# A change to a kernel

A Trainium2 kernel in raw Bass for eight cores. Each change is traced through the code before it is run; then its result is given, and at the end why.

## The inputs

From the reference program:

~~~python
D_MODEL = 1024
BATCH = 8
SEQ = 2048
DEPTH = 4
N_MIXERS = 3
N_A_LAYERS = (DEPTH + 2) // 3
N_B_LAYERS = (DEPTH + 1) // 3
N_C_LAYERS = DEPTH // 3
A_CHUNK = 128
A_GROUPS = 8
A_WIDTH = 3 * D_MODEL
A_GROUP_DIM = A_WIDTH // A_GROUPS
B_WIDTH = D_MODEL
B_WINDOWS = (2, 4, 8, 16)
B_GROUPS = len(B_WINDOWS)
B_GROUP_DIM = B_WIDTH // B_GROUPS
C_WIDTH = D_MODEL
C_KERNEL = 31
MLP_HIDDEN = 4 * D_MODEL
EPS = 1e-6
kernel_name = "interleaved_gmlp_pool_conformer_trunk"
def setup_inputs(seed: int = 0) -> dict:
    key = jax.random.key(seed)
    ks = iter(jax.random.split(key, 32))
    def nrm(shape, scale):
        return jax.random.normal(next(ks), shape, jnp.float32) * scale
    def gain(shape, noise=0.05):
        return 1.0 + nrm(shape, noise)
    na, nb, nc = N_A_LAYERS, N_B_LAYERS, N_C_LAYERS
    return {
        "x": nrm((BATCH, SEQ, D_MODEL), 1.0),
        "norm_mix": gain((DEPTH, D_MODEL)),
        "norm_mlp": gain((DEPTH, D_MODEL)),
        "norm_final": gain((D_MODEL,)),
        "a_w_in": nrm((na, D_MODEL, 2 * A_WIDTH), D_MODEL ** -0.5),
        "a_b_in": nrm((na, 2 * A_WIDTH), 0.01),
        "a_vn_g": gain((na, A_WIDTH)),
        "a_vn_b": nrm((na, A_WIDTH), 0.01),
        "a_w_s": nrm((na, A_GROUPS, A_CHUNK, A_CHUNK), A_CHUNK ** -0.5),
        "a_b_s": gain((na, A_GROUPS, A_CHUNK), 0.1),
        "a_w_out": nrm((na, A_WIDTH, D_MODEL), A_WIDTH ** -0.5),
        "b_w_in": nrm((nb, D_MODEL, B_WIDTH), D_MODEL ** -0.5),
        "b_w_grp": nrm((nb, B_GROUPS, B_GROUP_DIM, B_GROUP_DIM), B_GROUP_DIM ** -0.5),
        "b_b_grp": nrm((nb, B_GROUPS, B_GROUP_DIM), 0.01),
        "b_scale": gain((nb, B_WIDTH), 0.1),
        "b_w_out": nrm((nb, B_WIDTH, D_MODEL), B_WIDTH ** -0.5),
        "c_w_in": nrm((nc, D_MODEL, 2 * C_WIDTH), D_MODEL ** -0.5),
        "c_w_dw": nrm((nc, C_KERNEL, C_WIDTH), C_KERNEL ** -0.5),
        "c_b_dw": nrm((nc, C_WIDTH), 0.01),
        "c_ln_g": gain((nc, C_WIDTH)),
        "c_ln_b": nrm((nc, C_WIDTH), 0.01),
        "c_w_out": nrm((nc, C_WIDTH, D_MODEL), C_WIDTH ** -0.5),
        "m_w1": nrm((DEPTH, D_MODEL, MLP_HIDDEN), D_MODEL ** -0.5),
        "m_w2": nrm((DEPTH, MLP_HIDDEN, D_MODEL), MLP_HIDDEN ** -0.5),
    }
~~~

## The kernel

This version passes the check below. Parts that the changes do not touch are left out, as marked.

~~~python
import numpy as np
from contextlib import ExitStack
import concourse.bass as bass
import concourse.mybir as mybir
from concourse.bass_utils import run_bass_kernel_spmd
F32 = mybir.dt.float32
BF16 = mybir.dt.bfloat16
AF = mybir.ActivationFunctionType
ALU = mybir.AluOpType
D = 1024
KC = 8
AW = 3072
ACJ = 24
HID = 4096
EPS = 1e-6
B_WINDOWS = (2, 4, 8, 16)
CK = 31
NSLOT = 5
NSQ = 5
SLOT_ELEMS = 4096
def _pvec_layout():
    cols = {}
    n = 0
    def add(name, ncols):
        nonlocal n
        cols[name] = n
        n += ncols
# ... lines 28 to 41 left out
PCOLS, NPCOL = _pvec_layout()
def _cols(v):
    v = np.asarray(v, dtype=np.float32).reshape(-1, 128)
    return np.ascontiguousarray(v.T)
def build_pvec(inp):
    pv = np.zeros((128, NPCOL), dtype=np.float32)
    def put(name, v):
        c = _cols(v)
        pv[:, PCOLS[name]:PCOLS[name] + c.shape[1]] = c
# ... lines 51 to 64 left out
def build_toep(w_dw):
    w = np.asarray(w_dw, dtype=np.float32).reshape(CK, 8, 4, 32)
    out = np.zeros((4, 32, 8, 2, 32, 32), dtype=np.float32)
    for t in range(32):
        for to in range(32):
            k0, k1 = CK - 1 - to + t, t - to - 2
            if 0 <= k0 < CK:
                out[:, t, :, 0, :, to] = w[k0].transpose(1, 0, 2)
            if 0 <= k1 < CK:
                out[:, t, :, 1, :, to] = w[k1].transpose(1, 0, 2)
    return np.ascontiguousarray(out.reshape(128, 8, 2 * 32 * 32))
def rows(w):
    *lead, k, f = w.shape
    n = len(lead)
    w = w.reshape(*lead, k // 128, 128, f // 512, 512)
    return w.transpose(*range(n), n + 2, n + 1, n, n + 3).reshape(*lead, f // 512, 128, k * 4)
def build_blocks(inp):
    f = {n: np.asarray(inp[n], dtype=np.float32) for n in DENSE}
    out = {n: rows(f[n]) for n in ("a_w_in", "b_w_in", "b_w_out", "c_w_in", "c_w_out", "m_w1")}
    out["m_w2"] = f["m_w2"].reshape(4, 8, 4, 128, D).transpose(0, 1, 3, 2, 4).reshape(4, 8, 128, 4096)
    out["a_w_out"] = f["a_w_out"].reshape(2, 2, 12, 128, 4, 256).transpose(0, 4, 1, 3, 2, 5).reshape(2, 4, 2, 128, 3072)
    out["b_w_grp"] = f["b_w_grp"].reshape(1, 4, 2, 128, 256).transpose(0, 3, 1, 2, 4).reshape(1, 128, 2048)
    return {n: np.ascontiguousarray(w) for n, w in out.items()}
class Marks:
    def __init__(self, sems):
        self.sems = sems
        self.at = {}
        self.count = {}
        self.silent = True
    def start(self, silent):
        self.silent = silent
        self.count = {}
    def up(self, sem, *keys, by=1):
        n = self.count.get(sem, 0) + by
        self.count[sem] = n
        for key in keys:
            if self.silent and key in self.at:
                raise ValueError(f"marked twice: {key}")
            self.at[key] = (sem, n)
        return self.sems[sem], by
class Silent:
    def __getattr__(self, name):
        return lambda *args, **kwargs: self
class Engine:
    def __init__(self, e, marks):
        self.e = e
        self.marks = marks
        self.seen = {}
    def wait_ge(self, key):
        if key is None or self.marks.silent:
            return
        sem, n = self.marks.at[key]
        if self.seen.get(sem, 0) < n:
            self.seen[sem] = n
            self.e.wait_ge(self.marks.sems[sem], n)
class Ring:
    def __init__(self, n):
        self.n = n
        self.of = {}
        self.restart()
    def restart(self):
        self.order = list(range(self.n))
        self.held = [None] * self.n
    def take(self, use, among=None):
        slot = next(s for s in self.order if among is None or s in among)
        self.order.remove(slot)
        self.order.append(slot)
        old, self.held[slot] = self.held[slot], use
        self.of[use] = slot
        return slot, old
NT = 4
UNITS = [(2 * q + e, 2 * p + j) for q in range(4) for p in range(2) for e in range(2) for j in range(2)]
S = 512 * NT
PHASES = ("a0", "m0", "b1", "m1", "c2", "m2", "a3", "m3")
def xv(l, fb=None):
    return 9 * l + (1 if fb is None else 2 + fb)
def build_program():
    nc = bass.Bass("TRN2", target_bir_lowering=False)
    es = ExitStack()
    dram = {}
    def din(name, shape):
        dram[name] = nc.dram_tensor(name, list(shape), F32, kind="ExternalInput").ap()
# ... lines 147 to 161 left out
    out_d = nc.dram_tensor("out", [D, S], F32, kind="ExternalOutput").ap()
    def sb(name, shape, dt, stack=es):
        return stack.enter_context(nc.sbuf_tensor(name, list(shape), dt))
# ... lines 165 to 171 left out
    sems = {n: es.enter_context(nc.semaphore(n)) for n in sem_names}
# ... lines 173 to 188 left out
    banks = [es.enter_context(nc.psum_tensor(f"bank{i}", [128, 512], F32)) for i in range(8)]
# ... lines 190 to 208 left out
    def f32_view(lo):
        return uTf[:, lo * 512:(lo + 4) * 512].bitcast(F32).rearrange("p (g t) -> p g t", g=8)
# ... lines 211 to 235 left out
    def xs(kc, tt):
        return xT[:, kc, tt * 512:(tt + 1) * 512]
    def slot(r, use):
        return r.of.get(use, 0) if mark.silent else r.of[use]
    def bank(use):
        return banks[slot(bank_ring, use)]
    def w_slot(use, a):
        s = ring[slot(w_ring, use)]
        return s[:].rearrange("p (a b) -> p a b", a=a)
    def c_acc(dc, tt):
        return c_low[:, tt, dc, :] if tt < 2 else c_up[:, dc, tt - 2, :]
    def mlp_free(l):
        return {0: ("s", l, 3, 23), 1: ("pooled", 3, 0), 2: ("cent", 1, 7)}[l % 3]
    def before(l, mlp):
        if mlp:
            return ("x", 7, 3, xv(l))
        return ("x", 7, 3, xv(l - 1, 7)) if l else None
    def pe_take(pe, use, among=None):
        i, old = bank_ring.take(use, among)
        if old is not None:
            pe.wait_ge(("drained", old))
        return banks[i]
    def pe_stat(pe, k):
        bk = pe_take(pe, ("stat", k))
        for kc in range(KC):
            pe.wait_ge(("sq", k, kc))
            keys = [("sq_taken", k, kc)] + ([("stat", k)] if kc == 7 else [])
            pe.e.matmul(bk[:], lhsT=onesm[:], rhs=sqb[slot(sq_ring, (k, kc))][:], start=(kc == 0), stop=(kc == 7)).then_inc(*up("stat_mm", *keys))
    def pe_stat_sum(pe, k):
        bk = pe_take(pe, ("stat", k))
        pe.wait_ge(("sum", k))
        pe.e.matmul(bk[:], lhsT=onesm[:], rhs=sqb[slot(sq_ring, (k, 7))][:], start=True, stop=True).then_inc(*up("stat_mm", ("sq_taken", k, 7), ("stat", k)))
    def pe_w1(pe, l, i):
        fb, tt = UNITS[i]
        for fc in range(4):
            bk = pe_take(pe, ("w1", l, i, fc))
            pe.wait_ge(("w", "w1", l, fb))
            pe.wait_ge(("mh", l, tt, 7))
            w = w_slot(("w1", l, fb), 8)
            for kc in range(KC):
                mm = pe.e.matmul(bk[:], lhsT=w[:, kc, fc * 128:(fc + 1) * 128], rhs=h_all[tt][:, kc, :],
                                 start=(kc == 0), stop=(kc == 7))
            keys = [("w1", l, i, fc)] + ([("w_used", ("w1", l, fb))] if tt == 3 and fc == 3 else [])
            mm.then_inc(*up("banks", *keys))
    def pe_w2(pe, l, i):
        fb, tt = UNITS[i]
        for dc in range(KC):
            bk = pe_take(pe, ("w2", l, i, dc))
            pe.wait_ge(("w", "w2", l, fb))
            pe.wait_ge(("aT", l, i, 3))
            w = w_slot(("w2", l, fb), 4)
            for fc in range(4):
                mm = pe.e.matmul(bk[:], lhsT=w[:, fc, dc * 128:(dc + 1) * 128], rhs=m_aT[i % 2][:, fc, :],
                                 start=(fc == 0), stop=(fc == 3))
            keys = [("w2", l, i, dc)] + ([("w_used", ("w2", l, fb))] if tt == 3 and dc == 7 else [])
            mm.then_inc(*up("banks", *keys))
    def pe_mlp(pe, l):
# ... lines 293 to 295 left out
        for i in range(32):
            if first <= i + 1 < 32:
                pe_w1(pe, l, i + 1)
            if i in (2, 3):
                pe_stat_sum(pe, ("m", l, i))
            if i in (29, 30):
                pe_stat_sum(pe, ("n", l + 1, i - 29) if l < 3 else ("f", 3, i - 29))
            pe_w2(pe, l, i)
        if l == 3:
            pe_stat(pe, ("f", 3, 2))
            pe_stat(pe, ("f", 3, 3))
    def pe_mixer_a(pe, l):
        def bias_rows():
            for vp in range(6):
                bk = pe_take(pe, ("bv", l, vp))
                pe.wait_ge(("bvr", l))
                pe.e.matmul(bk[:], lhsT=onesm[0:1, :], rhs=a_bvr[:, vp * 512:(vp + 1) * 512], start=True, stop=True).then_inc(*up("banks", ("bv", l, vp)))
        def v_part(tt):
            for vp in range(6):
                if tt == 0 and vp == 3:
                    for half in range(2):
                        bk = pe_take(pe, ("tr", l, half))
# ... lines 318 to 321 left out
                        tr.then_inc(*up("banks", ("tr", l, half)))
                if tt == 0 and vp == 5:
                    for half in range(2):
                        bk = pe_take(pe, ("rs", l, half))
# ... lines 326 to 337 left out
        def u_group(tt, cj):
            bk = pe_take(pe, ("u", l, tt, cj))
            pe.wait_ge(("w", "wu", l, tt, cj // 4))
            pe.wait_ge(("h", l, tt, 7))
            w = w_slot(("wu", l, tt, cj // 4), 8)
            for kc in range(KC):
                mm = pe.e.matmul(bk[:], lhsT=w[:, kc, cj % 4 * 128:(cj % 4 + 1) * 128], rhs=hTp[tt % 2][:, kc, :], start=(kc == 0), stop=(kc == 7))
            keys = [("u", l, tt, cj)] + ([("w_used", ("wu", l, tt, cj // 4))] if cj % 4 == 3 else [])
            mm.then_inc(*up("banks", *keys))
        def s_group(tt, cj):
            bk = pe_take(pe, ("s", l, tt, cj))
            pe.wait_ge(("wmb", l))
            pe.wait_ge(("vn", l, tt, 3))
            for c in range(4):
                mm = pe.e.matmul(bk[:, c * 128:(c + 1) * 128], lhsT=a_v[:, c, cj * 128:(cj + 1) * 128], rhs=a_wmb[:, cj // 3, :], start=True, stop=True)
            mm.then_inc(*up("banks", ("s", l, tt, cj)))
        def o_part(tt):
            for dc in range(KC):
# ... lines 356 to 364 left out
                mm.then_inc(*up("banks", *keys))
                if dc == 4 and tt + 2 < NT and (l == 0 or tt):
                    pe_stat_sum(pe, ("n", l, tt + 2))
                if tt == 3 and dc in (4, 6):
                    pe_stat_sum(pe, ("m", l, dc // 2 - 2))
        if l == 0:
            pe_stat(pe, ("n", l, 0))
        bias_rows()
        v_part(0)
        if l == 3:
            pe_stat_sum(pe, ("n", l, 2))
        for tt in range(NT):
            lag = 2 if tt else 8
            for cj in range(ACJ):
                u_group(tt, cj)
                if l == 0 and tt == 0 and cj == 19:
                    pe_stat_sum(pe, ("n", l, 1))
                if cj >= lag:
                    s_group(tt, cj - lag)
# ... lines 384 to 388 left out
    def pe_mixer_b(pe, l):
        def p_part(tt):
            for dc in range(KC):
# ... lines 392 to 399 left out
                if (tt, dc) == (0, 4):
                    pe_stat_sum(pe, ("n", l, 2))
                if (tt, dc) == (1, 7):
                    pe_stat_sum(pe, ("n", l, 3))
        def g_part(tt):
            wg = w_slot(("bg", tt), 16)
            for g in (3, 2, 1, 0):
                for ec in range(2):
                    bk = pe_take(pe, ("g", tt, g, ec))
                    pe.wait_ge(("w", "bg", tt))
                    pe.wait_ge(("pooled", tt, g))
                    for kk in range(2):
                        mm = pe.e.matmul(bk[:], lhsT=wg[:, g * 2 + kk, ec * 128:(ec + 1) * 128], rhs=b_pooled[:, 2 * g + kk, :], start=(kk == 0), stop=(kk == 1))
                    keys = [("g", tt, g, ec)] + ([("w_used", ("bg", tt))] if (g, ec) == (0, 1) else [])
                    mm.then_inc(*up("banks", *keys))
        def o_part(tt, h):
            for dc in range(4 * h, 4 * h + 4):
                bk = pe_take(pe, ("bo", tt, dc))
                pe.wait_ge(("w", "bo", tt, h))
                pe.wait_ge(("y2", tt, 0))
                w = w_slot(("bo", tt, h), 8)
                for kc in range(KC):
                    mm = pe.e.matmul(bk[:], lhsT=w[:, kc, dc % 4 * 128:(dc % 4 + 1) * 128], rhs=hTp[tt % 2][:, kc, :], start=(kc == 0), stop=(kc == 7))
                keys = [("bo", tt, dc)] + ([("w_used", ("bo", tt, h))] if dc % 4 == 3 else [])
                mm.then_inc(*up("banks", *keys))
        p_part(0)
        p_part(1)
        p_part(2)
        g_part(0)
        p_part(3)
        for tt in range(NT):
            o_part(tt, 0)
            if tt + 1 < NT:
                g_part(tt + 1)
            if tt == 2:
                pe_stat_sum(pe, ("m", l, 0))
            o_part(tt, 1)
        pe_stat_sum(pe, ("m", l, 1))
    LOW, HIGH = (0, 1, 2, 3), (4, 5, 6, 7)
    def pe_mixer_c(pe, l):
        def glu(tt):
            for dc in range(KC):
                if tt < 2 and dc == 6:
                    pe_stat_sum(pe, ("n", l, tt + 2))
                for n in ("ca", "cg"):
                    bk = pe_take(pe, (n, tt, dc))
                    pe.wait_ge(("w", n, dc // 4))
                    pe.wait_ge(("h", l, tt, 7))
                    w = w_slot((n, dc // 4), 8)
                    for kc in range(KC):
                        mm = pe.e.matmul(bk[:], lhsT=w[:, kc, dc % 4 * 128:(dc % 4 + 1) * 128], rhs=hTp[tt % 2][:, kc, :], start=(kc == 0), stop=(kc == 7))
                    mm.then_inc(*up("banks", (n, tt, dc)))
        def conv(dc):
            y = c_yT[dc]
            pe.wait_ge(("spread", dc, 1))
            pe.wait_ge(("spread", dc, 3))
            pe.wait_ge(("yT", 3, dc))
            for j in range(4):
                bk = pe_take(pe, ("cv", dc, j), LOW)
                for c in range(8):
                    w0, w1 = (w_slot((n, dc % 2), 32)[:, j * 8 + c, :] for n in ("ca", "cg"))
                    pe.e.matmul(bk[:, c * 64:(c + 1) * 64], lhsT=w0, rhs=y[:, :, j * 8 + c], start=True, stop=False)
                    mm = pe.e.matmul(bk[:, c * 64 + 1:(c + 1) * 64], lhsT=w1, rhs=y[:, 0:63, j * 8 + c], start=False, stop=True)
                keys = [("w_used", (n, dc % 2)) for n in ("ca", "cg")] if j == 3 and dc > 5 else []
                mm.then_inc(*up("banks", ("cv", dc, j), *keys))
        def stat(bm, bq, tt, dc):
            for bk, n in ((bm, "cm"), (bq, "cq")):
                pe.wait_ge(("sq", (n, tt), dc))
                keys = [("sq_taken", (n, tt), dc)] + ([(n, tt)] if dc == 7 else [])
                pe.e.matmul(bk[:], lhsT=onesm[:], rhs=sqb[slot(sq_ring, ((n, tt), dc))][:], start=(dc == 0), stop=(dc == 7)).then_inc(
                    *up("stat_mm", *keys))
        def back01(tt):
            bm, bq = pe_take(pe, ("cm", tt + 2)), pe_take(pe, ("cq", tt + 2))
            bks = [pe_take(pe, ("co", tt, dc)) for dc in range(6)]
            for kc in range(KC):
                stat(bm, bq, tt + 2, kc)
                pe.wait_ge(("z", tt, kc))
                for dc in range(6):
                    pe.wait_ge(("w", "co", dc // 4))
                    w = w_slot(("co", dc // 4), 8)
                    mm = pe.e.matmul(bks[dc][:], lhsT=w[:, kc, dc % 4 * 128:(dc % 4 + 1) * 128], rhs=hTp[tt][:, kc, :], start=(kc == 0), stop=(kc == 7))
                    if kc == 7:
                        mm.then_inc(*up("banks", ("co", tt, dc)))
            back(tt, 6)
        def back(tt, first=0):
            for dc in range(first, KC):
                bk = pe_take(pe, ("co", tt, dc))
                pe.wait_ge(("z", tt, 7))
                w = w_slot(("co", dc // 4), 8)
                for kc in range(KC):
                    mm = pe.e.matmul(bk[:], lhsT=w[:, kc, dc % 4 * 128:(dc % 4 + 1) * 128], rhs=hTp[tt % 2][:, kc, :], start=(kc == 0), stop=(kc == 7))
                keys = [("co", tt, dc)] + ([("w_used", ("co", dc // 4))] if tt == 3 and dc % 4 == 3 else [])
                mm.then_inc(*up("banks", *keys))
        glu(0)
        glu(1)
        glu(2)
        glu(3)
        held = [(pe_take(pe, ("cm", tt), HIGH), pe_take(pe, ("cq", tt), HIGH)) for tt in range(2)]
        for dc in range(KC + 2):
            if dc < KC:
                conv(dc)
            if dc > 1:
                for tt in range(2):
                    stat(*held[tt], tt, dc - 2)
        back01(0)
        back01(1)
        pe_w1(pe, l, 0)
        pe_stat_sum(pe, ("m", l, 0))
        back(2)
        pe_w1(pe, l, 1)
        pe_stat_sum(pe, ("m", l, 1))
        back(3)
    def pe_program(e):
        pe = Engine(e, mark)
        pe.wait_ge(("consts",))
        for l in range(4):
            (pe_mixer_a, pe_mixer_b, pe_mixer_c)[l % 3](pe, l)
            pe_mlp(pe, l)
    def act_squares(act, k, tt, v):
        for kc in range(KC):
            i, old = sq_ring.take((k, kc))
            if old is not None:
                act.wait_ge(("sq_taken", *old))
            act.wait_ge(("x", kc, tt, v))
            act.e.activation(out=sqb[i][:], in_=xs(kc, tt), func=AF.Square).then_inc(*up("squares", ("sq", k, kc)))
    def act_inv(act, k, dst, free):
        act.wait_ge(("stat", k))
        act.wait_ge(free)
        act.e.activation(out=dst, in_=bank(("stat", k))[:], func=AF.Ln, bias=epst[:, 0:1], scale=1.0).then_inc(
            *up("log", ("log", k), ("drained", ("stat", k))))
        act.wait_ge(("log", k))
        act.e.activation(out=dst, in_=dst, func=AF.Exp, scale=-0.5).then_inc(*up("inv", ("inv", k)))
    def act_norm_inv(act, k):
        i, old = sd_ring.take(k)
        act_inv(act, k, sdb[i][:], ("sd_used", old) if old is not None else None)
    def act_norm(act, k, tt, v):
        act_squares(act, k, tt, v)
        act_norm_inv(act, k)
    def act_prep_squares(act, l, tt):
        act_squares(act, ("m", l, tt), tt, xv(l))
    def act_prep_inv(act, l, tt):
        act_inv(act, ("m", l, tt), m_rstd[tt], mlp_free(l) if tt < 2 else ("cent", 3, 7) if l == 2 else None)
    def act_w1(act, l, i):
        for fc in range(4):
            act.wait_ge(("rl", l, i, fc))
            act.wait_ge(("w2", l, i - 2, 7) if i > 1 else None)
            act.e.activation(out=m_aT[i % 2][:, fc, :], in_=m_rl[fc % 2][:], func=AF.Square).then_inc(*up("hidden", ("aT", l, i, fc)))
    def act_mlp(act, l):
        first = 2 if l == 2 else 0
        if first == 0:
            act_w1(act, l, 0)
        for i in range(32):
            if first <= i + 1 < 32:
                act_w1(act, l, i + 1)
            if i in (2, 3):
                act_prep_inv(act, l, i)
            if i in (1, 2):
                act_prep_squares(act, l, i + 1)
            if i in (29, 30):
                act_norm_inv(act, ("n", l + 1, i - 29) if l < 3 else ("f", 3, i - 29))
            if i in (28, 29):
                act_squares(act, ("n", l + 1, i - 28) if l < 3 else ("f", 3, i - 28), i - 28, xv(l, 7))
        if l < 3:
            act_squares(act, ("n", l + 1, 2), 2, xv(l, 7))
        else:
            act_norm(act, ("f", 3, 2), 2, xv(3, 7))
            act_norm(act, ("f", 3, 3), 3, xv(3, 7))
    def act_mixer_a(act, l):
        ia = l // 3
        bu = PCOLS[f"a_bu{ia}"]
        def v_part(tt):
            for vp in range(6):
                if tt == 0 and vp == 3:
                    act.wait_ge(("wmf", l, 1))
                    act.e.activation(out=a_wmb[:], in_=a_wmf, func=AF.Copy).then_inc(*up("wmb", ("wmb", l)))
                for c in range(4):
                    act.wait_ge(("vb", l, tt, vp, c))
                    act.wait_ge(("s", l, tt - 1, 23) if tt else before(l, False))
                    act.e.activation(out=a_v[:, c, vp * 512:(vp + 1) * 512], in_=bank(("v", l, tt, vp, c))[:], func=AF.Gelu_apprx_tanh).then_inc(
                        *up("gelu_v", ("gv", l, tt, vp, c), ("drained", ("v", l, tt, vp, c))))
        def v_root(tt):
            act.wait_ge(("aggr", l, tt))
            act.e.activation(out=a_sdv[:], in_=a_mv[:, :, 1], func=AF.Sqrt, bias=epst[:, 0:1], scale=1.0).then_inc(*up("v_root", ("v_root", l, tt)))
        def u_group(tt, cj):
            act.wait_ge(("u", l, tt, cj))
            act.wait_ge(("o", l, tt - 1, 7) if tt else ("S", l))
            act.wait_ge(("wmb", l))
            act.e.activation(out=a_uT[:, cj, :], in_=bank(("u", l, tt, cj))[:], func=AF.Gelu_apprx_tanh, bias=pv[:, bu + cj:bu + cj + 1], scale=1.0).then_inc(
                *up("gelu_u", ("gelu", l, tt, cj), ("drained", ("u", l, tt, cj))))
        if l == 0:
            act_norm(act, ("n", l, 0), 0, 0)
        for vp in range(6):
            act.wait_ge(("bv", l, vp))
            act.e.activation(out=a_brow[:, vp * 512:(vp + 1) * 512], in_=bank(("bv", l, vp))[:], func=AF.Copy, scale=float(D)).then_inc(
                *up("brow", ("brow", l, vp), ("drained", ("bv", l, vp))))
        act.wait_ge(("pv",))
        v_part(0)
        v_root(0)
        if l == 3:
            act_norm_inv(act, ("n", l, 2))
        for tt in range(NT):
            for cj in range(ACJ):
                u_group(tt, cj)
                if l == 0 and tt == 0 and cj == 10:
                    act_squares(act, ("n", l, 1), 1, 0)
                if l == 0 and tt == 0 and cj == 19:
                    act_norm_inv(act, ("n", l, 1))
            if tt + 1 < NT:
                v_part(tt + 1)
                v_root(tt + 1)
            if tt + 2 < NT and (l == 0 or tt):
                act_norm(act, ("n", l, tt + 2), tt + 2, 0 if l == 0 else xv(l - 1, 7))
        act_prep_squares(act, l, 0)
# ... lines 613 to 618 left out
        def p_part(tt):
            for dc in range(KC):
                act.wait_ge(("p", tt, dc))
                act.wait_ge(("pooled", tt - 2, 0) if tt > 1 else before(l, False))
                act.wait_ge(("halo", tt - 1) if tt > 1 else None)
                act.e.activation(out=b_pext[tt % 2][:, dc, 16:528], in_=bank(("p", tt, dc))[:], func=AF.Copy).then_inc(
                    *up("p", ("pext", tt, dc), ("drained", ("p", tt, dc))))
                if (tt, dc) == (0, 5):
                    act_norm_inv(act, ("n", l, 2))
        def y_part(tt):
            for g in (3, 2, 1, 0):
                for ec in range(2):
                    oc = 2 * g + ec
                    act.wait_ge(("g", tt, g, ec))
                    act.wait_ge(("bsp",))
                    act.wait_ge(("bo", tt - 2, 7) if tt > 1 else ("p", tt + 2, 7))
                    keys = [("y2", tt, g)] if ec else []
                    act.e.activation(out=hTp[tt % 2][:, oc, :], in_=bank(("g", tt, g, ec))[:], func=AF.Identity, bias=b_bsp[:, oc:oc + 1],
                                     scale=pv[:, bs + oc:bs + oc + 1]).then_inc(*up("grp", ("drained", ("g", tt, g, ec)), *keys))
        p_part(0)
        act_squares(act, ("n", l, 3), 3, xv(l - 1, 7))
        p_part(1)
        act_norm_inv(act, ("n", l, 3))
        p_part(2)
        y_part(0)
        p_part(3)
        y_part(1)
        y_part(2)
        act_prep_squares(act, l, 0)
        y_part(3)
        act_prep_inv(act, l, 0)
        act_prep_squares(act, l, 1)
        act_prep_inv(act, l, 1)
    def act_mixer_c(act, l):
        bd, lg, lb = PCOLS["c_bdw"], PCOLS["c_lng"], PCOLS["c_lnb"]
        def glu(tt):
            for dc in range(KC):
                if tt < 2 and dc == 7:
                    act_norm_inv(act, ("n", l, tt + 2))
                    if tt == 0:
                        act_squares(act, ("n", l, 3), 3, xv(l - 1, 7))
                act.wait_ge(("cg", tt, dc))
                act.wait_ge(("glu", tt, dc - 2) if dc > 1 else ("glu", tt - 1, dc + 6) if tt else before(l, False))
                act.e.activation(out=c_sg[dc % 2][:], in_=bank(("cg", tt, dc))[:], func=AF.Sigmoid).then_inc(
                    *up("sig", ("sig", tt, dc), ("drained", ("cg", tt, dc))))
        def evict(dc):
            for j in (0, 1):
                act.wait_ge(("cv", dc, j))
                act.wait_ge(("acc", dc - 2) if dc > 1 else ("cg", 2 + dc, 7))
                act.e.activation(out=c_cT[dc % 2].rearrange("p (b c) -> p c b", c=32)[:, j * 8:(j + 1) * 8, :],
                                 in_=bank(("cv", dc, j))[:].rearrange("p (c b) -> p c b", b=64), func=AF.Copy).then_inc(
                    *up("conv", ("cT", dc, j), ("drained", ("cv", dc, j))))
        def stat(tt, dc):
            for n, func in (("cm", AF.Identity), ("cq", AF.Square)):
                i, old = sq_ring.take(((n, tt), dc))
                if n == "cm" and dc == 7 and tt < 2:
                    last_cm[tt] = (i, old)
                    continue
                act.wait_ge(("sq_taken", *old))
                act.wait_ge(("acc_low" if tt < 2 else "acc", dc))
                act.e.activation(out=sqb[i][:], in_=c_acc(dc, tt), func=func, bias=pv[:, bd + dc:bd + dc + 1], scale=1.0).then_inc(
                    *up("squares", ("sq", (n, tt), dc)))
        def mean_square(tt):
            act.wait_ge(("cm", tt))
            act.wait_ge(("yT", 3, 7))
            act.e.activation(out=c_rs[tt], in_=bank(("cm", tt))[:], func=AF.Square).then_inc(*up("mean_sq", ("mean_sq", tt)))
        def moments(tt):
            act.wait_ge(("cm", tt))
            act.wait_ge(("cent", tt - 2, 7))
            act.e.activation(out=c_mean[tt % 2][:], in_=bank(("cm", tt))[:], func=AF.Copy).then_inc(*up("mean", ("drained", ("cm", tt))))
            act.wait_ge(("cq", tt))
            act.wait_ge(("nr", tt - 2, 7))
            act.e.activation(out=c_rs[tt % 2], in_=bank(("cq", tt))[:], func=AF.Copy).then_inc(*up("mean", ("mean", tt), ("drained", ("cq", tt))))
        def ln_inv(tt):
            act.wait_ge(("var", tt))
            act.e.activation(out=c_rs[tt % 2], in_=c_rs[tt % 2], func=AF.Ln, bias=epst[:, 0:1], scale=1.0).then_inc(*up("log", ("c_log", tt)))
            act.wait_ge(("c_log", tt))
            act.e.activation(out=c_rs[tt % 2], in_=c_rs[tt % 2], func=AF.Exp, scale=-0.5).then_inc(*up("cinv", ("cinv", tt)))
        def ln_chunk(tt, dc):
            act.wait_ge(("nr", tt, dc))
            act.wait_ge(("co", tt - 2, 7) if tt > 1 else ("acc", 7))
            act.e.activation(out=hTp[tt % 2][:, dc, :], in_=c_nr[dc % 2][:], func=AF.Silu, bias=pv[:, lb + dc:lb + dc + 1], scale=pv[:, lg + dc:lg + dc + 1]).then_inc(
                *up("z", ("z", tt, dc)))
        glu(0)
        glu(1)
        glu(2)
        glu(3)
        for dc in range(KC):
            evict(dc)
            if dc > 0:
                stat(0, dc - 1)
                stat(1, dc - 1)
        act.e.activation(out=warm[:], in_=epst[:], func=AF.Ln).then_inc(*up("log", ("warm",)))
        stat(0, 7)
        stat(1, 7)
        mean_square(0)
        mean_square(1)
        ln_inv(0)
        ln_inv(1)
        for tt in range(2):
            for dc in range(KC):
                ln_chunk(tt, dc)
                stat(tt + 2, dc)
            moments(tt + 2)
        ln_inv(2)
        ln_inv(3)
        for dc in range(KC):
            ln_chunk(2, dc)
            if dc == 1:
                act_prep_squares(act, l, 0)
        act_prep_inv(act, l, 0)
        for dc in range(KC):
            ln_chunk(3, dc)
            if dc == 1:
                act_prep_squares(act, l, 1)
            if dc == 3:
                act_w1(act, l, 0)
        act_prep_inv(act, l, 1)
        act_w1(act, l, 1)
    def act_program(e):
        act = Engine(e, mark)
        act.wait_ge(("consts",))
        for l in range(4):
            (act_mixer_a, act_mixer_b, act_mixer_c)[l % 3](act, l)
            act_mlp(act, l)
    def dve_norm(dve, k, l, tt, v, dst, free):
        sd = sdb[slot(sd_ring, k)]
        g = PCOLS[f"norm_mix{l}"]
        dve.wait_ge(("inv", k))
        dve.wait_ge(("pv",))
        dve.wait_ge(free)
        for kc in range(KC):
            dve.wait_ge(("x", kc, tt, v))
            keys = [("h", l, tt, kc)] + ([("sd_used", k)] if kc == 7 else [])
            dve.e.scalar_tensor_tensor(out=dst[:, kc, :], in0=xs(kc, tt), scalar=pv[:, g + kc:g + kc + 1], in1=sd[:], op0=ALU.mult, op1=ALU.mult).then_inc(
                *up("h", *keys))
    def dve_add(dve, use, dc, tt, v):
        dve.wait_ge(use)
        dve.wait_ge(("x", dc, tt, v - 1))
        dve.e.tensor_tensor(out=xs(dc, tt), in0=bank(use)[:], in1=xs(dc, tt), op=ALU.add).then_inc(
            *up("x_sum", ("x", dc, tt, v), ("drained", use)))
    def dve_after(dve, l, tt):
        if l < 3:
            if tt < 2:
                dve_norm(dve, ("n", l + 1, tt), l + 1, tt, xv(l, 7), hTp[tt], ("w1", l, 30 + tt, 3))
            return
        k = ("f", 3, tt)
        sd = sdb[slot(sd_ring, k)]
        g = PCOLS["norm_final"]
        dve.wait_ge(("inv", k))
        for kc in range(KC):
            dve.wait_ge(("x", kc, tt, xv(3, 7)))
            keys = [("y", kc, tt)] + ([("sd_used", k)] if kc == 7 else [])
            dve.e.scalar_tensor_tensor(out=xs(kc, tt), in0=xs(kc, tt), scalar=pv[:, g + kc:g + kc + 1], in1=sd[:], op0=ALU.mult, op1=ALU.mult).then_inc(
                *up("scaled", *keys))
    def dve_prep(dve, l, tt):
        g = PCOLS[f"norm_mlp{l}"]
        dve.wait_ge(mlp_free(l) if tt < 2 else None)
        dve.wait_ge(("x", 7, tt, xv(l)))
        for kc in range(KC):
            dve.e.tensor_scalar(out=h_all[tt][:, kc, :], in0=xs(kc, tt), scalar1=pv[:, g + kc:g + kc + 1], scalar2=None, op0=ALU.mult).then_inc(
                *up("mh", ("mh", l, tt, kc)))
    def dve_w1(dve, l, i):
        fb, tt = UNITS[i]
        for fc in range(4):
            dve.wait_ge(("w1", l, i, fc))
            dve.wait_ge(("inv", ("m", l, tt)))
            dve.wait_ge(("aT", l, i, fc - 2) if fc > 1 else ("aT", l, i - 1, fc + 2) if i else mlp_free(l))
            dve.e.scalar_tensor_tensor(out=m_rl[fc % 2][:], in0=bank(("w1", l, i, fc))[:], scalar=0.0, in1=m_rstd[tt], op0=ALU.max, op1=ALU.mult).then_inc(
                *up("relu", ("rl", l, i, fc), ("drained", ("w1", l, i, fc))))
    def dve_mlp(dve, l):
        first = 2 if l == 2 else 0
        if first == 0:
            dve_w1(dve, l, 0)
        for i in range(32):
            fb, tt = UNITS[i]
            if first <= i + 1 < 32:
                dve_w1(dve, l, i + 1)
            if i in (1, 2):
                dve_prep(dve, l, i + 1)
            if i in (30, 31):
                dve_after(dve, l, i - 30)
            for dc in range(KC):
                dve_add(dve, ("w2", l, i, dc), dc, tt, xv(l, fb))
        dve_after(dve, l, 2)
        dve_after(dve, l, 3)
    def dve_mixer_a(dve, l):
        ia = l // 3
        vg, vb = PCOLS[f"a_vng{ia}"], PCOLS[f"a_vnb{ia}"]
        def v_part(tt):
            for vp in range(6):
                if tt == 0 and vp == 3:
                    dve.wait_ge(("consts",))
                    for half in range(2):
                        dve.wait_ge(("tr", l, half))
                        dve.e.tensor_tensor(out=a_wmf[:, half * 4:half * 4 + 4, :], in0=bank(("tr", l, half))[:].rearrange("p (a b) -> p a b", a=4),
                                            in1=cmask[:].unsqueeze(1).broadcast_to([128, 4, 128]), op=ALU.mult).then_inc(
                            *up("masked", ("wmf", l, half), ("drained", ("tr", l, half))))
                if tt == 0 and vp == 5:
                    dve.wait_ge(("bsb", l))
                    dve.wait_ge(("pv",))
                    for cj in range(ACJ):
                        g = cj // 3
                        dve.wait_ge(("rs", l, g // 4))
                        keys = {11: [("drained", ("rs", l, 0))], 23: [("drained", ("rs", l, 1)), ("S", l)]}.get(cj, [])
                        dve.e.scalar_tensor_tensor(out=a_S[:, cj, :], in0=bank(("rs", l, g // 4))[:, g % 4 * 128:(g % 4 + 1) * 128],
                                                   scalar=pv[:, vb + cj:vb + cj + 1], in1=a_bsb[:, g, :], op0=ALU.mult, op1=ALU.add).then_inc(
                            *up("gain_bias", *keys))
                for c in range(4):
                    bk = bank(("v", l, tt, vp, c))
                    dve.wait_ge(("v", l, tt, vp, c))
                    dve.wait_ge(("brow", l, vp))
                    dve.e.tensor_tensor(out=bk[:], in0=bk[:], in1=a_brow[:, vp * 512:(vp + 1) * 512], op=ALU.add).then_inc(*up("v_bias", ("vb", l, tt, vp, c)))
                    if (vp, c) != (0, 0):
                        v_stat(tt, *((vp, c - 1) if c else (vp - 1, 3)))
            v_stat(tt, 5, 3)
        def v_stat(tt, vp, c):
            dve.wait_ge(("gv", l, tt, vp, c))
            dve.e.bn_stats(out=a_stats[:, c, vp, :], in_=a_v[:, c, vp * 512:(vp + 1) * 512]).then_inc(*up("v_stat", ("v_stat", l, tt, vp, c)))
# ... lines 838 to 851 left out
        def s_group(tt, cj):
            gt = a_gt[cj % 2]
            dve.wait_ge(("s", l, tt, cj))
            dve.wait_ge(("S", l))
            dve.e.scalar_tensor_tensor(out=gt[:].rearrange("p (a b) -> p a b", a=4), in0=bank(("s", l, tt, cj))[:].rearrange("p (a b) -> p a b", a=4),
                                       scalar=pv[:, vg + cj:vg + cj + 1], in1=a_S[:, cj:cj + 1, :].broadcast_to([128, 4, 128]), op0=ALU.mult, op1=ALU.add).then_inc(
                *up("gate", ("gate", l, tt, cj), ("drained", ("s", l, tt, cj))))
            dve.wait_ge(("gate", l, tt, cj))
            dve.wait_ge(("gelu", l, tt, cj))
            dve.e.tensor_tensor(out=a_uT[:, cj, :], in0=gt[:], in1=a_uT[:, cj, :], op=ALU.mult).then_inc(*up("gated", ("gu", l, tt, cj)))
# ... lines 862 to 866 left out
        for tt in range(NT):
            for cj in range(ACJ):
                s_group(tt, cj)
                if l == 0 and tt == 0 and cj == 14:
                    dve_norm(dve, ("n", l, 1), l, 1, v0, hTp[1], None)
            if tt + 1 < NT:
# ... lines 873 to 878 left out
            for dc in range(KC):
                dve_add(dve, ("o", l, tt, dc), dc, tt, xv(l))
                if tt + 2 < NT and dc == 4:
                    dve_norm(dve, ("n", l, tt + 2), l, tt + 2, v0, hTp[tt % 2], ("u", l, tt, 23))
    def dve_mixer_b(dve, l):
        bg, bs = PCOLS["b_bgrp"], PCOLS["b_scale"]
        v0 = xv(l - 1, 7)
        def halo(tt):
            dve.wait_ge(("pext", tt - 1, 7))
            dve.e.tensor_copy(out=b_pext[tt % 2][:, :, 0:16], in_=b_pext[(tt - 1) % 2][:, :, 512:528]).then_inc(*up("halo", ("halo", tt)))
# ... lines 889 to 941 left out
    def dve_mixer_c(dve, l):
        bd = PCOLS["c_bdw"]
        v0 = xv(l - 1, 7)
        def glu(tt, dc):
            dve.wait_ge(("ca", tt, dc))
            dve.wait_ge(("sig", tt, dc))
            dve.wait_ge(("yT", tt, dc - 2) if dc > 1 else ("yT", tt - 1, dc + 6) if tt else None)
            dve.e.tensor_tensor(out=c_y[:, dc % 2, :], in0=bank(("ca", tt, dc))[:], in1=c_sg[dc % 2][:], op=ALU.mult).then_inc(
                *up("glu", ("glu", tt, dc), ("drained", ("ca", tt, dc))))
            dve.wait_ge(("glu", tt, dc))
            dve.e.transpose(out=c_yT[dc][:, tt * 16:(tt + 1) * 16, :].rearrange("p b c -> p (b c)"), in_=c_y[:, dc % 2, :]).then_inc(*up("yT", ("yT", tt, dc)))
        def clear(i):
            dve.wait_ge(("cg", 3, 3 + 4 * i))
            for n in ("ca", "cg"):
                dve.e.memset(w_slot((n, i), 32).rearrange("p a b -> p (a b)").bitcast(F32), 0.0).then_inc(*up("clear", ("clear", n, i)))
        def spread(dc, q):
            lo, hi = 32 * q, 32 * q + 32
            for part, n in enumerate(("ca", "cg")):
                dve.wait_ge(("toep", dc))
                dve.wait_ge(("clear", n, dc % 2))
                dve.wait_ge(("cv", dc - 2, 3) if dc > 1 else None)
                src = w_slot(("toep", dc), 4)[lo:hi, 2 * (dc % 2) + part, :].rearrange("p (c t) -> p c t", t=32)
                keys = [("spread", dc, q)] if part else []
                dve.e.tensor_copy(out=w_slot((n, dc % 2), 32)[lo:hi, :, lo:hi], in_=src).then_inc(*up("spread", *keys))
# ... lines 966 to 974 left out
            if dc == 7:
                dve.wait_ge(("acc_low", 7))
                for tt in range(2):
                    dve.wait_ge(("sq_taken", *last_cm[tt][1]))
                    dve.e.tensor_scalar(out=sqb[last_cm[tt][0]][:], in0=c_acc(7, tt), scalar1=pv[:, bd + 7:bd + 8], scalar2=None, op0=ALU.add).then_inc(
                        *up("shifted", ("sq", ("cm", tt), 7)))
            dve.e.transpose(out=c_up[:, dc, :, :].rearrange("p t s -> p (t s)"), in_=c_cT[dc % 2][:, 1024:2048]).then_inc(*up("acc", ("acc", dc)))
        def ln_head01(tt):
            dve.wait_ge(("cq", tt))
            dve.wait_ge(("mean_sq", tt))
            dve.e.tensor_tensor(out=c_rs[tt], in0=bank(("cq", tt))[:], in1=c_rs[tt], op=ALU.subtract).then_inc(*up("var", ("var", tt), ("drained", ("cq", tt))))
            dve.wait_ge(("sd_used", ("n", l, 3)))
            dve.e.tensor_copy(out=c_mean[tt][:], in_=bank(("cm", tt))[:]).then_inc(*up("var", ("mean", tt), ("drained", ("cm", tt))))
        def ln_head(tt):
            rs, tmp = c_rs[tt % 2], c_nr[0]
            dve.wait_ge(("mean", tt))
            dve.wait_ge(("z", 1, 7) if tt > 1 else None)
            dve.wait_ge(("var", tt - 1) if tt else None)
            dve.e.tensor_tensor(out=tmp[:], in0=c_mean[tt % 2][:], in1=c_mean[tt % 2][:], op=ALU.mult).then_inc(*up("var", ("mm", tt)))
            dve.wait_ge(("mm", tt))
            dve.e.tensor_tensor(out=rs, in0=rs, in1=tmp[:], op=ALU.subtract).then_inc(*up("var", ("var", tt)))
        def ln_chunk(tt, dc):
            nr = c_nr[dc % 2]
            dve.wait_ge(("acc", dc))
            dve.wait_ge(("mean", tt))
            dve.wait_ge(("var", tt | 1))
            dve.wait_ge(("z", tt, dc - 2) if dc > 1 else ("z", tt - 1, dc + 6) if tt else None)
            dve.e.scalar_tensor_tensor(out=nr[:], in0=c_acc(dc, tt), scalar=pv[:, bd + dc:bd + dc + 1], in1=c_mean[tt % 2][:],
                                       op0=ALU.add, op1=ALU.subtract).then_inc(*up("cent", ("cent", tt, dc)))
            dve.wait_ge(("cent", tt, dc))
            dve.wait_ge(("cinv", tt))
            dve.e.tensor_tensor(out=nr[:], in0=nr[:], in1=c_rs[tt % 2], op=ALU.mult).then_inc(*up("cent", ("nr", tt, dc)))
        def back(tt):
            for dc in range(KC):
                dve_add(dve, ("co", tt, dc), dc, tt, xv(l))
        dve.wait_ge(before(l, False))
        for tt in range(NT):
            for dc in range(KC):
                glu(tt, dc)
                if tt == 3 and dc == 4:
                    clear(0)
                if tt == 3 and dc == 6:
                    spread(0, 2)
                    spread(0, 3)
            if tt < 2:
                dve_norm(dve, ("n", l, tt + 2), l, tt + 2, v0, hTp[tt], ("cg", tt, 7))
        clear(1)
        spread(1, 2)
        spread(1, 3)
        for dc in range(KC):
            evict(dc)
            if dc + 2 < KC:
                spread(dc + 2, 2)
                spread(dc + 2, 3)
        for tt in range(NT):
            if tt == 0:
                ln_head01(0)
                ln_head01(1)
            if tt == 2:
                ln_head(2)
                ln_head(3)
            for dc in range(KC):
                ln_chunk(tt, dc)
                if tt == 3 and dc == 3:
                    dve_w1(dve, l, 0)
                if tt and dc == (3 if tt == 3 else 1):
                    back(tt - 1)
            if tt == 1:
                dve_prep(dve, l, 0)
            if tt == 2:
                dve_prep(dve, l, 1)
        dve_w1(dve, l, 1)
        back(3)
    def dve_program(e):
        dve = Engine(e, mark)
        for l in range(4):
            (dve_mixer_a, dve_mixer_b, dve_mixer_c)[l % 3](dve, l)
            dve_mlp(dve, l)
    def load(pool, use, src):
        i, old = w_ring.take(use)
        if old is not None:
            pool.wait_ge(("w_used", old))
        pool.e.dma_start(out=ring[i][:, 0:src.shape[-1]], in_=src, max_dma_last_dim=8192).then_inc(*up("w_in%d" % i, ("w", *use), by=16))
    def sum_squares(pool, k):
        for kc in range(1, KC):
            s = sqb[slot(sq_ring, (k, kc))]
            pool.wait_ge(("sq", k, kc))
            if kc == 1:
                pool.wait_ge(last_sum[0])
            else:
                pool.wait_ge(("part", k, kc - 1))
            keys = [("sq_taken", k, kc), ("part", k, kc)] if kc < 7 else [("sum", k)]
            if kc == 1:
                keys.append(("sq_taken", k, 0))
            pool.e.tensor_tensor(out=s[:] if kc == 7 else sqsum[:], in0=sqb[slot(sq_ring, (k, 0))][:] if kc == 1 else sqsum[:], in1=s[:], op=ALU.add).then_inc(
                *up("presum", *keys))
        last_sum[0] = ("sum", k)
    def pool_mlp(pool, l):
        for fb in range(8):
            load(pool, ("w1", l, fb), dram["m_w1"][l, fb])
            if fb == 1 and l == 2:
                sum_squares(pool, ("m", l, 0))
                sum_squares(pool, ("m", l, 1))
            if fb == 2:
                sum_squares(pool, ("m", l, 2))
                sum_squares(pool, ("m", l, 3))
            load(pool, ("w2", l, fb), dram["m_w2"][l, fb])
        if l == 3:
            sum_squares(pool, ("f", 3, 0))
            sum_squares(pool, ("f", 3, 1))
    def pool_mixer_a(pool, l):
        ia = l // 3
        w_in, w_out = dram["a_w_in"][ia], dram["a_w_out"][ia]
        def v_part(tt):
            for vp in range(6):
                load(pool, ("wv", l, tt, vp), w_in[6 + vp])
                if tt == 0 and l == 3 and vp in (0, 1, 3):
                    sum_squares(pool, ("n", l, (vp + 1) // 2))
                if (l, tt, vp) == (0, 1, 1):
                    sum_squares(pool, ("n", l, 1))
        if l == 3:
            pool.wait_ge(before(2, True))
        pool.e.dma_start(out=a_bvr, in_=dram["a_b_in"][ia:ia + 1, AW:2 * AW], max_dma_last_dim=8192).then_inc(*up("bv_in%d" % ia, ("bvr", l), by=16))
        if l == 0:
            pool.wait_ge(("x", 1, 0, 0))
            pool.wait_ge(("x", 5, 0, 0))
        v_part(0)
        for tt in range(NT):
            for q in range(6):
                load(pool, ("wu", l, tt, q), w_in[q])
            if tt + 1 < NT:
                v_part(tt + 1)
            for dp in range(4):
                for h in range(2):
                    load(pool, ("wo", l, tt, dp, h), w_out[dp, h])
                    if (dp, h) == (3, 0) and tt < 2 and (l == 0 or tt):
                        sum_squares(pool, ("n", l, tt + 2))
        sum_squares(pool, ("m", l, 0))
        sum_squares(pool, ("m", l, 1))
    def pool_mixer_b(pool, l):
        def p_part(tt):
            for h in range(2):
                load(pool, ("bi", tt, h), dram["b_w_in"][0, h])
                if 2 * tt + h in (0, 1, 3, 5):
                    sum_squares(pool, ("n", l, {0: 0, 1: 1, 3: 2, 5: 3}[2 * tt + h]))
        def o_part(tt, h):
            load(pool, ("bo", tt, h), dram["b_w_out"][0, h])
        def g_part(tt):
            load(pool, ("bg", tt), dram["b_w_grp"][0])
        p_part(0)
        p_part(1)
        p_part(2)
        g_part(0)
        p_part(3)
        for tt in range(NT):
            o_part(tt, 0)
            if tt == 3:
                sum_squares(pool, ("m", l, 0))
            if tt + 1 < NT:
                g_part(tt + 1)
            o_part(tt, 1)
        sum_squares(pool, ("m", l, 1))
    def pool_mixer_c(pool, l):
        for h in range(2):
            for n, o in (("ca", 0), ("cg", D)):
                load(pool, (n, h), dram["c_w_in"][0, o // 512 + h])
                if (n, h) != ("ca", 1):
                    sum_squares(pool, ("n", l, {("ca", 0): 0, ("cg", 0): 1, ("cg", 1): 2}[n, h]))
        i, old = w_ring.take(("toep", 0))
        pool.wait_ge(("w_used", old))
        for dc in range(KC):
            w_ring.of[("toep", dc)] = i
        def toep(dc):
            pool.wait_ge(("spread", dc - 2, 1) if dc > 1 else None)
            pool.wait_ge(("spread", dc - 2, 3) if dc > 1 else None)
            pool.e.dma_start(out=ring[i][:, dc % 2 * 2048:(dc % 2 + 1) * 2048], in_=dram["toep"][:, dc, :], max_dma_last_dim=8192).then_inc(
                *up("toep%d" % (dc % 2), ("toep", dc), by=16))
        def spread(dc, q):
            lo, hi = 32 * q, 32 * q + 32
            for part, n in enumerate(("ca", "cg")):
                pool.wait_ge(("toep", dc))
                pool.wait_ge(("clear", n, dc % 2))
                pool.wait_ge(("cv", dc - 2, 3) if dc > 1 else None)
                src = w_slot(("toep", dc), 4)[lo:hi, 2 * (dc % 2) + part, :].rearrange("p (c t) -> p c t", t=32)
                keys = ([("spread", dc, q)] + ([("w_used", ("toep", 0))] if dc == 7 else [])) if part else []
                if q == 0:
                    keys = keys[:1]
                pool.e.tensor_copy(out=w_slot((n, dc % 2), 32)[lo:hi, :, lo:hi], in_=src).then_inc(*up("spread_p", *keys))
        toep(0)
        toep(1)
        sum_squares(pool, ("n", l, 3))
        for dc in range(KC):
            spread(dc, 0)
            spread(dc, 1)
            if dc + 2 < KC:
                toep(dc + 2)
        for h in range(2):
            load(pool, ("co", h), dram["c_w_out"][0, h])
    def pool_program(e):
        pool = Engine(e, mark)
        pool.e.memset(onesf[:], 1.0).then_inc(*up("consts", ("onesf",)))
        pool.e.memset(onesm[:], 1.0 / D).then_inc(*up("consts"))
        pool.e.memset(epst[:], EPS).then_inc(*up("consts"))
# ... lines 1178 to 1189 left out
        def load_x(tt, after):
            sp.wait_ge(after)
            n = 1 if tt else 2
            for h in range(2 * n):
                k = 4 // n
                sp.e.dma_start(out=xT[:, h * k:h * k + k, tt * 512:(tt + 1) * 512],
                               in_=dram["x"][h * k * 128:(h + 1) * k * 128, tt * 512:(tt + 1) * 512].rearrange("(kc p) s -> p kc s", p=128)).then_inc(
                    *up("x_in%d" % (tt * 2 + 2 + h if tt else h), *[("x", h * k + j, tt, 0) for j in range(k)], by=16))
        def spatial(l):
            ia = l // 3
            sp.wait_ge(before(2, True) if l else ("inv", ("n", 0, 0)))
            sp.e.dma_start(out=a_wst, in_=dram["a_w_s"][ia].rearrange("g t s -> t g s")).then_inc(*up("ws_in%d" % ia, ("wst", l), by=16))
            sp.e.dma_start(out=a_bsb.rearrange("p g t -> p (g t)"), in_=dram["a_b_s"][ia].partition_broadcast(128)).then_inc(
                *up("bs_in%d" % ia, ("bsb", l), by=16))
# ... lines 1204 to 1218 left out
    def restart(silent):
        mark.start(silent)
        last_sum[0] = None
        for r in (bank_ring, w_ring, sq_ring, sd_ring):
            r.restart()
# ... lines 1224 to 1235 left out
N_CORES = 8
WEIGHTS = ("a_b_in", "a_w_s")
DENSE = ("a_w_in", "a_w_out", "b_w_in", "b_w_grp", "b_w_out", "c_w_in", "c_w_out", "m_w1", "m_w2")
def kernel(**inputs):
    x = np.asarray(inputs["x"], dtype=np.float32)
    shared = {n: np.ascontiguousarray(np.asarray(inputs[n], dtype=np.float32)) for n in WEIGHTS}
    shared["a_b_s"] = np.ascontiguousarray(np.asarray(inputs["a_b_s"], dtype=np.float32)).reshape(2, 8 * 128)
    shared["pvec"] = build_pvec(inputs)
    shared.update(build_blocks(inputs))
    shared["toep"] = build_toep(np.asarray(inputs["c_w_dw"])[0])
    nc = build_program()
    maps = [dict(shared, x=np.ascontiguousarray(x[i].T)) for i in range(N_CORES)]
    res = run_bass_kernel_spmd(nc, maps, core_ids=list(range(N_CORES)))
    return np.stack([np.ascontiguousarray(np.asarray(r["out"], dtype=np.float32).T) for r in res.results], axis=0)
~~~

## The check

Each version is built for the chip and then run in the instruction-level simulator with its race detector on. The run must end, and the outputs must be finite and agree with the reference within bounds. A version can fail by a data race, a semaphore race, a deadlock, NaN or inf, wrong values, a read of memory that it has not written, or a refusal by the build. The simulator fills memory that was never written with NaN and refuses most reads of bytes that still belong to an earlier tile.

## Change 1, to the kernel above

~~~diff
--- before.py
+++ after.py
@@ -504,10 +504,10 @@
         back01(0)
         back01(1)
         pe_w1(pe, l, 0)
-        pe_stat_sum(pe, ("m", l, 0))
+        pe_stat(pe, ("m", l, 0))
         back(2)
         pe_w1(pe, l, 1)
-        pe_stat_sum(pe, ("m", l, 1))
+        pe_stat(pe, ("m", l, 1))
         back(3)
     def pe_program(e):
         pe = Engine(e, mark)
@@ -1072,9 +1072,6 @@
     def pool_mlp(pool, l):
         for fb in range(8):
             load(pool, ("w1", l, fb), dram["m_w1"][l, fb])
-            if fb == 1 and l == 2:
-                sum_squares(pool, ("m", l, 0))
-                sum_squares(pool, ("m", l, 1))
             if fb == 2:
                 sum_squares(pool, ("m", l, 2))
                 sum_squares(pool, ("m", l, 3))
~~~

### Trace

1. The diff, in order.
   - Hunk 1 (`pe_mixer_c`): the calls for keys ("m",2,0) and ("m",2,1) change from `pe_stat_sum` (one matmul on the summed slot) to `pe_stat` (eight accumulating matmuls). It touches one PSUM bank each, `sqb` slots, semaphore `stat_mm`.
   - Hunk 2 (`pool_mlp`): for l == 2, fb == 1, the two `sum_squares` calls go. It touches `sqsum`, `sqb`, semaphore `presum`, `last_sum`.

2. Values. Is the sum still the same? `pe_stat` multiplies by `onesm` (1/D) slot by slot, `start=(kc == 0), stop=(kc == 7)`, in one bank. The result is the same mean of squares. ACT writes every slot under ("sq",k,kc) and PE waits on each. This closes.

3. Marks. Pool used to mark ("sq_taken",k,0..6) and ("sum",k). Now PE marks all eight ("sq_taken",k,kc), with ("stat",k) at kc 7. Nothing is marked twice. ("sum",k) had two readers: `pe_stat_sum`, now replaced for these keys, and `last_sum`, which now carries ("sum",("n",2,3)) into ("m",2,2). Pool alone touches `sqsum`, so that chain stays valid.

4. Who now frees square slots? NSQ = 5 (the ring's construction is left out, but the constant is printed). `act_squares` takes eight slots per key: kc 0–4 reuse earlier holders, kc 5 reuses its own kc 0 and waits ("sq_taken",k,0). Formerly Pool released it independently of PE's program position. Now PE must be inside `pe_stat(k)` before ACT can pass kc 5.

5. First call, k = ("m",2,0). ACT issues it after `ln_chunk(2, 1)`. PE has to finish `back01(1)` and `pe_w1(2,0)` first. Banks, naming b0..b7 in ring order as `back01(0)` begins: cm2=b0, cq2=b1, co(0,0..5)=b2..b7, co(0,6)=b0, co(0,7)=b1. Then cm3=b2, cq3=b3, co(1,0..3)=b4..b7, co(1,4)=b0, co(1,5)=b1, co(1,6)=b2, co(1,7)=b3. `pe_w1` takes b4..b7, `pe_stat` takes b0. Those were held by co(1,0..4), drained by DVE's `back(1)` after `ln_chunk(2,1)`, which needs no later ACT squares. The weights of w1(2,0) wait only on ("w_used",("ca",1)), set at conv 7. PE therefore arrives, and the first call completes.

6. Second call, k = ("m",2,1). ACT runs `ln_chunk(3,0)`, `ln_chunk(3,1)`, then `act_prep_squares(act, l, 1)`. Slots for kc 0–4 come from ("m",2,0) kc 3–7, already taken. At kc 5 ACT waits for ("sq_taken",("m",2,1),0). Only after this does ACT reach `if dc == 3: act_w1(act, l, 0)`.

7. Can PE reach `pe_stat(pe, ("m", l, 1))`? It first runs `back(2)` and `pe_w1(pe, l, 1)`. Banks of `back(2)`: co(2,0..2)=b1,b2,b3, held by drained co(1,5..7); co(2,3)=b4 needs ("drained",("w1",2,0,0)); co(2,4)=b5 needs fc 1; co(2,5)=b6 needs ("drained",("w1",2,0,2)).

8. Who drains w1(2,0,2)? DVE in `dve_w1(dve, l, 0)`, at tt 3, dc 3. It gets there: `ln_chunk(3,2)` and `(3,3)` need z(3,0) and z(3,1), both issued before ACT's squares, and inv ("m",2,0) exists. fc 0 and fc 1 wait only on `mlp_free` and drain b4, b5. fc 2 waits `("aT", l, i, fc - 2)` = ("aT",2,0,0). That mark is made by `act_w1(act, l, 0)`, which sits behind the squares in ACT's stream.

9. The cycle: ACT at square kc 5 waits for PE's `pe_stat` of ("m",2,1); PE waits at co(2,5) for the drain of w1(2,0,2); DVE waits at fc 2 for aT(2,0,0); ACT cannot issue it. Could another engine break it? Pool no longer reads these squares, and no other instruction carries the awaited marks. The Trainium skill describes VectorE and ScalarE queues as strict FIFO and matmuls as in program order, so nothing is overtaken.

10. In the earlier form Pool freed kc 0 upon ("sq",k,1), letting ACT reach `act_w1` without PE. The removed block carried exactly that release.

11. Weighing: values, marks and the first call hold. The second call closes a wait cycle on every schedule, given five slots. No race precedes it in the changed lines. The forecast is a hang in layer 2's conformer mixer.

Verdict before the run: it deadlocks (chance of passing: 4 in 100).

### Result

The version deadlocked.

~~~text
DeadlockException: Deadlock detected!
simulate(): machine quiescent with 5 timeline(s) still parked — deadlock:
  Core 0: PE waits for DVE, DVE waits for ACT, ACT waits for PE.
  Core 0: PE is stuck at I-22426 (EventSemaphore, just before kernel.py:490): relu (Sem122) is 258 and must be >= 259. DVE I-8623 (TensorScalarPtr, kernel.py:787) would add 1, but comes 1 instruction after I-8622, where DVE is stuck; 253 more instructions would add to it.
  Core 0: DVE is stuck at I-8622 (EventSemaphore, just before kernel.py:787): hidden (Sem123) is 256 and must be >= 257. ACT I-3321 (Activation, kernel.py:546) would add 1, but comes 14 instructions after I-3307, where ACT is stuck; 255 more instructions would add to it.
  Core 0: ACT is stuck at I-3307 (EventSemaphore, just before kernel.py:524): stat_mm (Sem114) is 99 and must be >= 100. PE I-22492 (Matmult, kernel.py:263) would add 1, but comes 66 instructions after I-22426, where PE is stuck; 35 more instructions would add to it.
  Core 0: PL is stuck at I-869 (EventSemaphore, just before kernel.py:1057): banks (Sem113) is 1315 and must be >= 1326. PE I-22434 (Matmult, kernel.py:490) would add 1, but comes 8 instructions after I-22426, where PE is stuck; 1104 more instructions would add to it.
  Core 0: SP is stuck at I-63 (EventSemaphore, just before kernel.py:1198): x_sum (Sem124) is 592 and must be >= 608. DVE I-8628 (TensorTensor, kernel.py:758) would add 1, but comes 6 instructions after I-8622, where DVE is stuck; 559 more instructions would add to it.
~~~

## Trying a fix

Steps 6 to 9 of the trace found this cycle: PE is stuck at line 490 on `relu` 259, DVE at 787 on `hidden` 257, ACT at 524 on `stat_mm` 100. ACT must issue `act_w1(act, l, 0)` before the squares of ("m",2,1).

~~~diff
--- before.py
+++ after.py
@@ -730,8 +730,7 @@
         for dc in range(KC):
             ln_chunk(3, dc)
-            if dc == 1:
-                act_prep_squares(act, l, 1)
             if dc == 3:
                 act_w1(act, l, 0)
+                act_prep_squares(act, l, 1)
         act_prep_inv(act, l, 1)
         act_w1(act, l, 1)
~~~

DVE can now finish `dve_w1(dve, l, 0)` and `back(2)` before ACT blocks at square 5, so PE gets its banks, passes `pe_w1(pe, l, 1)` and reaches `pe_stat`. Slot order in the rings is unchanged. The new risk is a wait on `ln_chunk(3, 4)` onward: DVE needs only z(3,2), already issued, and `back(3)` needs PE only after `pe_stat`. Left-out buffer aliases remain a small risk. Chance of passing: 91 in 100.

The patched version passed the check.

The run confirms that the patched order ends with right values in the simulator; it was not run on a chip. The patch cures the ring and keeps both `pe_stat` calls. It gives up the squares' start ahead of `ln_chunk(3, 2)`.

By the code, moving `pe_stat(pe, ("m", l, 1))` ahead of `back(2)` instead would close another cycle. It would take b1, and co(2,7) would need b1 again. Its drain is in `act_prep_inv(act, l, 1)`, behind ACT's `ln_chunk(3, 4)`. That chunk needs DVE's `ln_chunk(3, 4)`, which stands behind `back(2)` and so behind co(2,7).

"DVE needs only z(3,2)" is true of `ln_chunk(3, 4)` alone. `ln_chunk(3, 5)` waits for z(3,3), issued before the squares, and `ln_chunk(3, 6)` for z(3,4), issued after them. That wait is harmless, since DVE has finished `back(2)` by then and PE can reach `pe_stat`.

## Why change 1 failed

The rule, from code and message: a slot's release must not lie behind work that needs what its waiter has queued behind the wait. Before the change `sum_squares` on Pool released kc 0 of ("m",2,1) once kc 1 was squared. ACT then needed PE only up to `pe_stat_sum` of ("m",2,0), ahead of `back(2)`, and went on to `act_w1`.

A chip would hang too: the Trainium skill's page on hangs names unsatisfiable semaphore waits as a cause.

The trace in hindsight. The forecast was right. Step 9 decided it, resting on steps 6 to 8.

Step 8 has one false phrase: "fc 0 and fc 1 wait only on `mlp_free`". fc 0 and fc 1 of `dve_w1` also wait on `("w1", l, i, fc)` and `("inv", ("m", l, tt))`. Both were met, since DVE stopped at fc 2, so the finding holds.

Step 10's "without PE" is too broad. At kc 4 of ("m",2,1) ACT reuses the slot of ("m",2,0) kc 7, and its mark `sq_taken` came from PE's `pe_stat_sum` in the earlier form too. That matmul stands ahead of `back(2)`, so it closes no cycle.

The result settles the doubt about the first call: it completed, as step 5 held. Step 4 took five slots from `NSQ`, the ring's construction being left out; the stop at the mark of kc 0 agrees. The patched version keeps the eight matmuls per key, so the order of ACT's work, and not `pe_stat` as such, was at fault.

To carry over. When the release of a ring's slots moves to another engine and one burst takes more slots than the ring has (eight from five here), follow the new releaser's program up to that release and check that nothing before it needs work queued behind the burst on the waiting engine.
